# A change to a kernel

A Trainium2 kernel in raw Bass for eight cores. Each change is traced through the code before it is run; then its result is given, and at the end why.

## The inputs

From the reference program:

~~~python
D_MODEL = 1024
BATCH = 8
SEQ = 2048
DEPTH = 4
DEC_BATCH = 128
DEC_SEQ = 8
PAST_LEN = 16384
PAGE_SIZE = 128
POOL_WINDOWS = (2, 4, 8, 16)
N_POOL_GROUPS = len(POOL_WINDOWS)
POOL_GROUP_DIM = D_MODEL // 8
WIDTH_A = N_POOL_GROUPS * POOL_GROUP_DIM
POOL_BUF = max(POOL_WINDOWS) - 1
CHUNK = 128
N_SGU_HEADS = 8
SGU_HEAD_DIM = D_MODEL // N_SGU_HEADS
WIDTH_B = N_SGU_HEADS * SGU_HEAD_DIM
D_FF = 4 * D_MODEL
D_IN = WIDTH_A + 2 * WIDTH_B + 2 * D_MODEL
EPS = 1e-6
kernel_name = "pool_sgu_gated_hybrid_step"
def setup_inputs(seed: int = 0) -> dict:
    key = jax.random.key(seed)
    ks = jax.random.split(key, 24)
    f32 = jnp.float32
    def nrm(k, shape, scale):
        return jax.random.normal(k, shape, f32) * scale
    return {
        "x_prompt": nrm(ks[0], (BATCH, SEQ, D_MODEL), 1.0),
        "x_sample": nrm(ks[1], (DEC_BATCH, DEC_SEQ, D_MODEL), 1.0),
        "state_pool": nrm(ks[2], (DEPTH, DEC_BATCH, POOL_BUF, WIDTH_A), 1.0),
        "w_in": nrm(ks[3], (DEPTH, D_MODEL, D_IN), D_MODEL ** -0.5),
        "w_pool_grp": nrm(ks[4], (DEPTH, N_POOL_GROUPS, POOL_GROUP_DIM, POOL_GROUP_DIM), POOL_GROUP_DIM ** -0.5),
        "pool_scale": 1.0 + nrm(ks[5], (DEPTH, WIDTH_A), 0.1),
        "w_spatial": nrm(ks[6], (DEPTH, N_SGU_HEADS, CHUNK, CHUNK), 0.1),
        "b_spatial": 1.0 + nrm(ks[7], (DEPTH, N_SGU_HEADS, CHUNK), 0.1),
        "ln_v_g": 1.0 + nrm(ks[8], (DEPTH, WIDTH_B), 0.05),
        "ln_v_b": nrm(ks[9], (DEPTH, WIDTH_B), 0.02),
        "w_branch_a": nrm(ks[10], (DEPTH, WIDTH_A, D_MODEL), WIDTH_A ** -0.5),
        "w_branch_b": nrm(ks[11], (DEPTH, WIDTH_B, D_MODEL), WIDTH_B ** -0.5),
        "w_out": nrm(ks[12], (DEPTH, D_MODEL, D_MODEL), D_MODEL ** -0.5),
        "w_up": nrm(ks[13], (DEPTH, D_MODEL, D_FF), D_MODEL ** -0.5),
        "w_down": nrm(ks[14], (DEPTH, D_FF, D_MODEL), D_FF ** -0.5),
        "g_pre_mix": 1.0 + nrm(ks[15], (DEPTH, D_MODEL), 0.05),
        "g_post_mix": 1.0 + nrm(ks[16], (DEPTH, D_MODEL), 0.05),
        "g_pre_ffn": 1.0 + nrm(ks[17], (DEPTH, D_MODEL), 0.05),
        "g_post_ffn": 1.0 + nrm(ks[18], (DEPTH, D_MODEL), 0.05),
    }
~~~

## The kernel

This version passes the check below. Parts that the changes do not touch are left out, as marked.

~~~python
import numpy as np
from collections import deque
from contextlib import ExitStack
import concourse.bass as bass
import concourse.mybir as mybir
from concourse.bass_utils import run_bass_kernel_spmd
F32 = mybir.dt.float32
BF16 = mybir.dt.bfloat16
I32 = mybir.dt.int32
AF = mybir.ActivationFunctionType
ALU = mybir.AluOpType
D = 1024
DIN = 4608
DFF = 4096
DEPTH = 4
NCORES = 8
SEQ = 2048
EPS = 1e-6
TMAX = 768
NTOK = SEQ + 128
BLOCKS = [(0, 768, False), (768, 768, False), (1536, 512, True)]
C_A, C_U, C_V, C_GA, C_GB = 0, 512, 1536, 2560, 3584
NSLOT = 4
SLOT_ELEMS = 4096
ROT_BANKS = [0, 1, 2, 3, 4, 5]
AUX_BANKS = [6, 7]
NRING = 24
NX = 6
GRAN = 32
NSG = 5
SAME_ENGINE_SYNC = True
class Sched:
# ... lines 33 to 39 left out
        self.lw = {}
# ... lines 41 to 48 left out
    def add_sem(self, key):
        name = "s_" + "_".join(str(k) for k in (key if isinstance(key, tuple) else (key,)))
        self.sems[key] = self.es.enter_context(self.nc.semaphore(name))
        self.val[key] = 0
    def op(self, eng, reads, writes, emit, semkey=None, inc=1, extra=()):
        e = self.eng[eng]
        own = semkey if semkey is not None else eng
        deps = {}
        def add(d):
            if d is None:
                return
            k, v = d
            if k == eng and (eng == "pe" or not SAME_ENGINE_SYNC):
                return
            if deps.get(k, 0) < v:
                deps[k] = v
        for r in reads:
            add(self.lw.get(r))
        for w in writes:
            add(self.lw.get(w))
            for k, v in self.rd.get(w, {}).items():
                add((k, v))
        for d in extra:
            add(d)
        for k, v in deps.items():
            if self.seen[eng].get(k, 0) >= v:
                continue
            e.wait_ge(self.sems[k], v)
            self.seen[eng][k] = v
        inst = emit(e)
        self.val[own] += inc
        inst.then_inc(self.sems[own], inc)
        tick = (own, self.val[own])
        for w in writes:
            self.lw[w] = tick
            self.rd[w] = {}
        for r in reads:
            d = self.rd.setdefault(r, {})
            if d.get(own, 0) < tick[1]:
                d[own] = tick[1]
        return tick
    def dma(self, reads, writes, out, in_):
        i = self.ring
        self.ring = (self.ring + 1) % NRING
        key = ("d", i)
        prev = (key, self.val[key])
        return self.op("sp", reads, writes, lambda e: e.dma_start(out=out, in_=in_), semkey=key, inc=16,
                       extra=(prev,) if prev[1] > 0 else ())
    def finish(self):
        e = self.eng["sp"]
        for i in range(NRING):
            key = ("d", i)
            if self.val[key] > 0:
                e.wait_ge(self.sems[key], self.val[key])
def build():
    nc = bass.Bass("TRN2", target_bir_lowering=False)
    def din(name, shape):
        return nc.dram_tensor(name, shape, F32, kind="ExternalInput").ap()
    def dout(name, shape):
        return nc.dram_tensor(name, shape, F32, kind="ExternalOutput").ap()
# ... lines 109 to 135 left out
    with es:
        S = Sched(nc, es)
        def sb(name, shape, dt):
            return es.enter_context(nc.sbuf_tensor(name, shape, dt))
        hT = sb("hT", [128, 8, NTOK], BF16)
        R = sb("R", [128, 32 * TMAX], BF16)
        oT = sb("oT", [128, 6, 1024], F32)
# ... lines 143 to 146 left out
        wslot = [sb(f"wslot{i}", [128, SLOT_ELEMS], BF16) for i in range(NSLOT)]
        AW = 896
        LD = 16
# ... lines 150 to 178 left out
        rr = sb("rr", [128, 8], F32)
        epsq = sb("epsq", [128, 8], F32)
        nra = sb("nra", [128, 8], F32)
        nry = sb("nry", [128, 8], F32)
        nrt = sb("nrt", [128, 8], F32)
# ... lines 184 to 188 left out
        ps = [es.enter_context(nc.psum_tensor(f"ps{i}", [128, 512], F32)) for i in range(8)]
        st = {"rot": 0, "aux": 0, "sg": 0, "x": 0, "slot": 0, "alt": 0, "sqj": 0, "htok": 0}
        def nxt(name, n):
            v = st[name]
            st[name] = (v + 1) % n
            return v
        def bank():
            return ROT_BANKS[nxt("rot", len(ROT_BANKS))]
        def aux():
            return AUX_BANKS[nxt("aux", len(AUX_BANKS))]
        def alt_eng():
            st["alt"] ^= 1
            return "act" if st["alt"] else "dve"
        def copy_op(eng, reads, writes, out, in_):
            if eng == "act":
                return S.op("act", reads, writes, lambda e: e.activation(out=out, in_=in_, func=AF.Copy))
            return S.op("dve", reads, writes, lambda e: e.tensor_copy(out=out, in_=in_))
        def span(lo, hi):
            return [("R", q) for q in range(lo // GRAN, (hi + GRAN - 1) // GRAN)]
        def chunk(base, c, t0, n):
            return span(base + c * TMAX + t0, base + c * TMAX + t0 + n)
        def chunks(base, cs, t0, n):
            return [k for c in cs for k in chunk(base, c, t0, n)]
        def b3row(i, f0=0, n=1024):
            return span(O_B3 + i * 1024 + f0, O_B3 + i * 1024 + f0 + n)
        def aek(g, lo, hi):
            return span(O_AE + 2 * (g * AW + lo), O_AE + 2 * (g * AW + hi))
        def hk(t0, n):
            return [("hT", t) for t in range(t0 // 128, (t0 + n) // 128)]
        xfree = deque(range(NX))
        def xslot():
            v = xfree.popleft()
            return v, xin[v], ("xin", v)
        def xdone(slot):
            xfree.append(slot[0])
        bgq = deque()
        pace = {"rate": 0.0, "acc": 0.0}
        def set_pace(total):
            pace["rate"] = len(bgq) / total
            pace["acc"] = 0.0
        def tick(weight):
            pace["acc"] += pace["rate"] * weight
            while bgq and pace["acc"] >= 1.0:
                pace["acc"] -= 1.0
                for f in bgq.popleft():
                    f()
        def bg_step():
            for f in bgq.popleft():
                f()
        def drain_bg():
            while bgq:
                for f in bgq.popleft():
                    f()
        class Steps:
            def __init__(self):
                self.at = {}
            def add(self, step, f):
                self.at.setdefault(step, []).append(f)
            def flush(self):
                if self.at:
                    bgq.extend(self.at.get(q, []) for q in range(max(self.at) + 1))
        slab_list = deque()
        sfree = deque(range(NSLOT))
        sready = deque()
        def pump(limit=NSLOT, extra=()):
            while sfree and slab_list and limit > 0:
                limit -= 1
                src_ap, kc, ncols = slab_list.popleft()
                s = sfree.popleft()
                dst = wslot[s][:, 0:kc * ncols].rearrange("p (k n) -> p k n", k=kc)
                S.op("pool", [], [("wslot", s)], lambda e, dst=dst, src_ap=src_ap: e.dma_start(out=dst, in_=src_ap),
                     semkey=("w", s), inc=16, extra=extra)
                sready.append((s, dst))
        def take():
            return sready.popleft()
        def release(slab):
            sfree.append(slab[0])
            pump()
        def wview(w2d, c0, ncols):
            return w2d.rearrange("(k p) n -> p k n", p=128)[:, :, c0:c0 + ncols]
        def lngcol(l, c):
            return pcB[:, l * 8 + c: l * 8 + c + 1]
        def pscol(l, g):
            return pcB[:, 32 + l * 4 + g: 32 + l * 4 + g + 1]
        def x_src(tile):
            return xs if tile == 16 else xp[128 * tile:128 * (tile + 1), :]
        def x_dst(tile):
            return ys if tile == 16 else yp[128 * tile:128 * (tile + 1), :]
        def proj_group(kc, lhs_fn, rhs_fn, reads, N, b=None, start=True, stop=True):
            if b is None:
                b = bank()
            def emit(e):
                last = None
                for k in range(kc):
                    last = e.matmul(ps[b][:, 0:N], lhsT=lhs_fn(k), rhs=rhs_fn(k), start=(start and k == 0),
                                    stop=(stop and k == kc - 1))
                return last
            S.op("pe", reads, [("ps", b)], emit)
            return b
        def load_rows(which, kind, l):
            S.dma([], [("grow", which)], grow[which][:], g_all[kind][l:l + 1, :].broadcast_to([128, 1024]))
        def evict_out(b, i, half, between=None):
            q = nxt("sqj", 2)
            S.op("act", [("ps", b)], [("sqj", q), ("ssh", half, i)],
                 lambda e: e.activation(out=sqj[q][:, 0:512], in_=ps[b][:, 0:512], func=AF.Square,
                                        accum_out=ssh[half][:, i:i + 1]))
            if between is not None:
                between()
            S.op("dve", [("ps", b), ("grow", 0)], [("oT", i, half), ("ps", b)],
                 lambda e: e.tensor_tensor(out=oT[:, i, half * 512:(half + 1) * 512], in0=ps[b][:, 0:512],
                                           in1=grow[0][:, half * 512:(half + 1) * 512], op=ALU.mult))
        def sum_halves(n):
            S.op("dve", [("ssh", h, i) for h in range(2) for i in range(n)], [("ssq", i) for i in range(n)],
                 lambda e: e.tensor_tensor(out=ssq[:, 0:n], in0=ssh[0][:, 0:n], in1=ssh[1][:, 0:n], op=ALU.add))
        def square_acc(i, dst, dkey):
            q = nxt("sqj", 2)
            S.op("act", [("oT", i, 0), ("oT", i, 1)], [("sqj", q), dkey],
                 lambda e: e.activation(out=sqj[q][:, :], in_=oT[:, i, :], func=AF.Square, accum_out=dst))
        def newton(n, akeys, emit_a, dst, dkey):
            S.op("dve", akeys, ["nra"], emit_a)
            ai, ti, yi = (t[:, 0:n].bitcast(I32) for t in (nra, nrt, nry))
            a, t, y = nra[:, 0:n], nrt[:, 0:n], nry[:, 0:n]
            S.op("dve", ["nra"], ["nrt"],
                 lambda e: e.tensor_scalar(out=ti, in0=ai, scalar1=1, scalar2=None, op0=ALU.logical_shift_right))
            S.op("dve", ["nrt"], ["nry"],
                 lambda e: e.tensor_scalar(out=yi, in0=ti, scalar1=-1.0, scalar2=float(0x5f3759df), op0=ALU.mult, op1=ALU.add))
            for it in range(3):
                S.op("dve", ["nry"], ["nrt"], lambda e: e.tensor_tensor(out=t, in0=y, in1=y, op=ALU.mult))
                S.op("dve", ["nrt", "nra"], ["nrt"],
                     lambda e: e.scalar_tensor_tensor(out=t, in0=t, scalar=-0.5, in1=a, op0=ALU.mult, op1=ALU.mult))
                out, okey = (dst, dkey) if it == 2 else (y, "nry")
                S.op("dve", ["nrt", "nry"], [okey],
                     lambda e, out=out: e.scalar_tensor_tensor(out=out, in0=t, scalar=1.5, in1=y, op0=ALU.add, op1=ALU.mult))
        def rsqrt(n, corr):
            keys = [("ssq", i) for i in range(n)]
            if corr:
                newton(n, keys + ["epsq"],
                       lambda e: e.scalar_tensor_tensor(out=nra[:, 0:n], in0=ssq[:, 0:n], scalar=1.0 / 1024.0,
                                                        in1=epsq[:, 0:n], op0=ALU.mult, op1=ALU.add), rr[:, 0:n], "rr")
            else:
                newton(n, keys,
                       lambda e: e.tensor_scalar(out=nra[:, 0:n], in0=ssq[:, 0:n], scalar1=1.0 / 1024.0, scalar2=EPS,
                                                 op0=ALU.mult, op1=ALU.add), rr[:, 0:n], "rr")
        def eps_term(tiles):
            n, t0 = len(tiles), tiles[0]
            S.op("dve", [("ms", t) for t in tiles], ["epsq"],
                 lambda e: e.tensor_scalar(out=epsq[:, 0:n], in0=ms[:, t0:t0 + n], scalar1=1.0 / 1024.0, scalar2=EPS,
                                           op0=ALU.mult, op1=ALU.add))
            S.op("dve", ["epsq"], ["epsq"],
                 lambda e: e.scalar_tensor_tensor(out=epsq[:, 0:n], in0=epsq[:, 0:n], scalar=EPS, in1=epsq[:, 0:n],
                                                  op0=ALU.mult, op1=ALU.mult))
        def make_h(i, norm, qh):
            okeys = [("oT", i, 0), ("oT", i, 1)]
            if norm:
                S.op("dve", okeys + ["rr", ("grow", 1)], [("htok", qh)],
                     lambda e: e.scalar_tensor_tensor(out=htok[qh][:, :], in0=oT[:, i, :], scalar=rr[:, i:i + 1],
                                                      in1=grow[1][:], op0=ALU.mult, op1=ALU.mult))
            else:
                S.op("dve", okeys + [("grow", 1)], [("htok", qh)],
                     lambda e: e.tensor_tensor(out=htok[qh][:, :], in0=oT[:, i, :], in1=grow[1][:], op=ALU.mult))
        def trans_h(tile, qh, eng="act"):
            b = aux()
            pv = ps[b][:, :].bitcast(BF16).rearrange("p (c t) -> p c t", c=8)
            def emit(e):
                last = None
                for c in range(8):
                    last = e.transpose(out=pv[:, c, :], in_=htok[qh][:, c * 128:(c + 1) * 128], identity=ident16[:])
                return last
            S.op("pe", [("htok", qh), "ident16"], [("ps", b)], emit)
            copy_op(eng, [("ps", b)], [("hT", tile)], hT[:, :, tile * 128:(tile + 1) * 128], pv)
        def h_steps(P, at, tiles, norm, pitch):
            for i, tile in enumerate(tiles):
                q = {}
                def mk(i=i, q=q):
                    q["q"] = nxt("htok", 2)
                    make_h(i, norm, q["q"])
                P.add(at + pitch * i, mk)
                P.add(at + pitch * i + pitch, lambda tile=tile, q=q: trans_h(tile, q["q"]))
            return at + pitch * (len(tiles) - 1) + 3
        def init_steps(tiles):
            P = Steps()
            n = len(tiles)
            for i, tile in enumerate(tiles):
                P.add(i, lambda i=i, tile=tile: S.dma([], [("oT", i, 0), ("oT", i, 1)], oT[:, i, :], x_src(tile)))
                P.add(i + 5, lambda i=i: square_acc(i, ssq[:, i:i + 1], ("ssq", i)))
            P.add(n + 7, lambda: rsqrt(n, False))
            h_steps(P, n + 8, tiles, True, 1)
            P.flush()
        def post(i, tile, slot):
            S.op("dve", [("oT", i, 0), ("oT", i, 1), "rr", slot[2]], [("oT", i, 0), ("oT", i, 1)],
                 lambda e: e.scalar_tensor_tensor(out=oT[:, i, :], in0=oT[:, i, :], scalar=rr[:, i:i + 1],
                                                  in1=slot[1][:], op0=ALU.mult, op1=ALU.add))
            S.dma([("oT", i, 0), ("oT", i, 1)], [("xd", tile)], x_dst(tile), oT[:, i, :])
            xdone(slot)
        def xload(tile, first_x):
            slot = xslot()
            S.dma([] if first_x else [("xd", tile)], [slot[2]], slot[1][:], x_src(tile) if first_x else x_dst(tile))
            return slot
        def boundary_steps(l, kind, tiles, more, pre):
            n = len(tiles)
            P = Steps()
            slots = {}
            first_x = l == 0 and kind == 0
            def ld(i):
                slots[i] = xload(tiles[i], first_x)
            def stat(i):
                if kind == 0:
                    square_acc(i, ms[:, tiles[i]:tiles[i] + 1], ("ms", tiles[i]))
                else:
                    square_acc(i, ssq[:, i:i + 1], ("ssq", i))
            def start():
                sum_halves(n)
                rsqrt(n, kind == 1)
            for i in range(min(pre, n)):
                ld(i)
            if more:
                P.add(0, lambda: load_rows(1, 2 if kind == 0 else 0, l if kind == 0 else l + 1))
            if kind == 1:
                P.add(0, lambda: eps_term(tiles))
            P.add(1, start)
            p = 4
            for i in range(n):
                if i >= pre:
                    P.add(p - 4 + 2 * i, lambda i=i: ld(i))
                P.add(p + 2 * i, lambda i=i: post(i, tiles[i], slots[i]))
                if more:
                    P.add(p + 3 + 2 * i, lambda i=i: stat(i))
            if more and kind == 0:
                h_steps(P, p + 1, tiles, False, 2)
            elif more:
                e = p + 3 + 2 * (n - 1)
                P.add(e + 2, lambda: rsqrt(n, False))
                h_steps(P, e + 4, tiles, True, 2)
            P.flush()
        def prep_steps(l):
            sl = {}
            def ld_wsp():
                sl["wsp"] = xslot()
                S.dma([], [sl["wsp"][2]], sl["wsp"][1][:].rearrange("p (h s) -> p h s", h=8), w_sp[l].rearrange("h t s -> t h s"))
                sl["bsb"] = xslot()
                S.dma([], [sl["bsb"][2]], sl["bsb"][1][:], b_sp[l:l + 1, :].broadcast_to([128, 1024]))
                sl["bb"] = xslot()
                S.dma([], [sl["bb"][2]], sl["bb"][1][:], ln_b[l:l + 1, :].broadcast_to([128, 1024]))
                sl["wpg"] = xslot()
                S.dma([], [sl["wpg"][2]], sl["wpg"][1][:, 0:512].rearrange("p (g d) -> p g d", g=4), w_pg[l].rearrange("g c d -> c g d"))
            def casts():
                S.op("dve", [sl["wpg"][2]], ["wpg"],
                     lambda e: e.tensor_copy(out=wpg[:].rearrange("p g d -> p (g d)"), in_=sl["wpg"][1][:, 0:512]))
                S.op("dve", [sl["bb"][2]], ["bb16"], lambda e: e.tensor_copy(out=bb16[:], in_=sl["bb"][1][:]))
                xdone(sl["wpg"])
                xdone(sl["bb"])
            def release_stage():
                xdone(sl["wsp"])
                xdone(sl["bsb"])
            def wm(h0):
                b = aux()
                def emit(e):
                    last = None
                    for hh in range(4):
                        last = e.transpose(out=ps[b][:, hh * 128:(hh + 1) * 128],
                                           in_=sl["wsp"][1][:, (h0 + hh) * 128:(h0 + hh + 1) * 128], identity=ident[:])
                    return last
                S.op("pe", [sl["wsp"][2], "ident"], [("ps", b)], emit)
                S.op("dve", [("ps", b), "trilT"], [("WmT", h0)],
                     lambda e: e.tensor_tensor(out=WmT[:, h0:h0 + 4, :], in0=ps[b][:, :].rearrange("p (a t) -> p a t", a=4),
                                               in1=trilT[:].unsqueeze(1).broadcast_to([128, 4, 128]), op=ALU.mult))
            def ws(h0):
                b = aux()
                def emit(e):
                    last = None
                    for hh in range(4):
                        last = e.matmul(ps[b][:, hh * 128:(hh + 1) * 128], lhsT=rep16[:, :],
                                        rhs=WmT[:, h0 + hh, 0:8].unsqueeze(1).broadcast_to([128, 16, 8]), start=True, stop=True)
                    return last
                S.op("pe", [("WmT", h0), "rep16"], [("ps", b)], emit)
                S.op("dve", [("ps", b), "bmask"], [("WsT", h0)],
                     lambda e: e.tensor_tensor(out=WsT[:, h0:h0 + 4, :], in0=ps[b][:, :].rearrange("p (a t) -> p a t", a=4),
                                               in1=bmask[:].unsqueeze(1).broadcast_to([128, 4, 128]), op=ALU.mult))
            def cc(h0, samp):
                b = aux()
                Wt, wkey = (WsT, "WsT") if samp else (WmT, "WmT")
                def emit(e):
                    last = None
                    for hh in range(4):
                        last = e.matmul(ps[b][:, hh * 128:(hh + 1) * 128], lhsT=bb16[:, (h0 + hh) * 128:(h0 + hh + 1) * 128],
                                        rhs=Wt[:, h0 + hh, :], start=True, stop=True)
                    return last
                S.op("pe", [(wkey, h0), "bb16"], [("ps", b)], emit)
# ... lines 477 to 488 left out
            P = Steps()
# ... lines 490 to 499 left out
            P.add(10 if l else 7, lambda: cc(4, False))
            P.add(11 if l else 8, lambda: cc(0, True))
            P.add(12 if l else 9, lambda: cc(4, True))
            P.add(12 if l else 9, release_stage)
            P.flush()
        blk_tiles = [list(range(0, 6)), list(range(6, 12)), list(range(12, 17))]
        stg_next = deque()
        def load_state(l):
            slot = xslot()
            view = slot[1][:, :].rearrange("p (a f) -> p a f", a=2)
            for hh in range(2):
                S.dma([], [slot[2]], view[0:120, hh, :], sp_in[l, hh * 120:(hh + 1) * 120, :])
            stg_next.append(slot)
        def mix_phase(l, bi, between=None):
            p0, npr, samp = BLOCKS[bi]
            T = npr + (128 if samp else 0)
            NT = T // 128
            subs = [(0, 384), (384, T - 384)]
            SBASE = LD + npr
            H = p0
            first = l == 0 and bi == 0
            W_A, W_V, W_U, W_GA, W_GB = 1.3, 0.15, 0.15, 0.7, 1.7
            set_pace(8 * W_A + 2 * NT * W_V + 16 * W_U + 16 * W_GA + 15 * W_GB)
            vs = xslot() if samp else None
            if samp:
# ... lines 525 to 527 left out
            def v_group(slab, half, i):
                slh, svh = slab
                issamp = samp and i == NT - 1
                b = proj_group(8, lambda k: hT[:, k, H + i * 128:H + (i + 1) * 128], lambda k: svh[:, k, :],
                               [("wslot", slh)] + hk(H + i * 128, 128), 512)
                if issamp:
                    S.op("act", [("ps", b)], [vs[2]],
                         lambda e: e.activation(out=vs[1][:, half * 512:(half + 1) * 512],
                                                in_=ps[b][:, 0:512], func=AF.Gelu_apprx_tanh))
                    S.op("dve", [vs[2]], [("vstats", i, half)],
                         lambda e: e.bn_stats(out=vstats[:, i, half, :], in_=vs[1][:, half * 512:(half + 1) * 512]))
                else:
                    S.op("act", [("ps", b)], b3row(i, half * 512, 512),
                         lambda e: e.activation(out=B3[:, i, half * 512:(half + 1) * 512], in_=ps[b][:, 0:512],
                                                func=AF.Gelu_apprx_tanh))
                    S.op("dve", b3row(i, half * 512, 512), [("vstats", i, half)],
                         lambda e: e.bn_stats(out=vstats[:, i, half, :], in_=B3[:, i, half * 512:(half + 1) * 512]))
            allae = [k for g in range(4) for k in aek(g, 0, LD)]
            if bi == 0:
                S.op("dve", [], allae, lambda e: e.memset(aext[:, :, 0:LD], 0.0))
            else:
                S.op("dve", ["atail"], allae, lambda e: e.tensor_copy(out=aext[:, :, 1:LD], in_=atail[:, :, :]))
            def samp_state():
                for hh in range(2):
                    b = aux()
                    def emit(e, b=b, hh=hh):
                        last = None
                        for g in range(4):
                            last = e.transpose(out=ps[b][:, g * 128:g * 128 + 120], in_=stg[0:120, hh, g * 128:(g + 1) * 128],
                                               identity=ident[0:120, 0:120])
                        return last
                    S.op("pe", [stk, "ident"], [("ps", b)], emit)
                    for g in range(4):
# ... lines 561 to 563 left out
                        copy_op("dve", [("ps", b)], aek(g, lo, lo + 8 * 23), dst, srcp)
                S.dma([], [("sps_old", l)], sps[l, :, 0:7, :],
                      sp_in[l].rearrange("(q r) f -> q r f", r=15)[:, 8:15, :])
            anw = xslot() if samp else None
# ... lines 568 to 594 left out
                    def emit(e, b=b):
                        last = None
                        for g in range(4):
                            last = e.transpose(out=ps[b][0:15, g * 128:(g + 1) * 128], in_=aext[:, g, npr + LD - 15:npr + LD],
                                               identity=ident[:])
                        return last
# ... lines 601 to 606 left out
                    def emit2(e, b=b):
                        last = None
                        for g in range(4):
                            last = e.transpose(out=ps[b][:, g * 128:(g + 1) * 128], in_=anw[1][:, g * 128:(g + 1) * 128],
                                               identity=ident[:])
                        return last
# ... lines 613 to 622 left out
                    def E(off, length):
                        return aext[:, g, LD + c0 + off: LD + c0 + off + length]
                    def Tm(t, off, length):
                        return t[:, 15 + off: 15 + off + length]
# ... lines 627 to 630 left out
                    def E(off, length):
                        return aext[:, g, SBASE:SBASE + 368].rearrange("p (q r) -> p q r", r=23)[
                            :, :, 15 + off:15 + off + length]
                    def Tm(t, off, length):
                        return t[:, 0:368].rearrange("p (q r) -> p q r", r=23)[:, :, 15 + off:15 + off + length]
# ... lines 636 to 670 left out
            def pooling(seg):
                out = []
                for (gA, gB) in ((3, 2), (1, 0)):
                    A = pool_chain(gA, seg, tmpA[0], tmpA[1], [("tmpA", 0), ("tmpA", 1)], t3, "t3")
                    Bc = pool_chain(gB, seg, tmpB[0], tmpB[1], [("tmpB", 0), ("tmpB", 1)], t3p, "t3p")
                    for i in range(max(len(A), len(Bc))):
                        if i < len(A):
                            out.append(A[i])
                        if i < len(Bc):
                            out.append(Bc[i])
                return out
            def u_group(slab, h, n, n0, N):
                sl, sv = slab
                hh = h % 4
                b = proj_group(8, lambda k: sv[:, k, hh * 128:(hh + 1) * 128], lambda k: hT[:, k, H + n0:H + n0 + N],
                               [("wslot", sl)] + hk(H + n0, N), N)
                S.op("act", [("ps", b)], chunk(O_B0, h, n0, N),
                     lambda e: e.activation(out=B0[:, h, n0:n0 + N], in_=ps[b][:, 0:N], func=AF.Gelu_apprx_tanh))
# ... lines 689 to 702 left out
            def samp_v():
                i = NT - 1
                S.op("act", [vs[2], "vrs", "vnm"], b3row(i),
                     lambda e: e.activation(out=B3[:, i, :], in_=vs[1][:, :], func=AF.Identity,
                                            scale=vrs[:, i:i + 1], bias=vnm[:, i:i + 1]))
            def samp_out():
                i = NT - 1
                S.op("act", [vs[2], "vrs", "vnm"], [vs[2]],
                     lambda e: e.activation(out=vs[1][:, :], in_=vs[1][:, :], func=AF.Identity,
                                            scale=vrs[:, i:i + 1], bias=vnm[:, i:i + 1]))
                rows = []
                for src in (ln_g, ln_b):
                    row = xslot()
                    S.dma([], [row[2]], row[1][:], src[l:l + 1, :].broadcast_to([128, 1024]))
                    rows.append(row)
                return rows
            def samp_out2(rows):
                for row, op in zip(rows, (ALU.mult, ALU.add)):
                    S.op("dve", [vs[2], row[2]], [vs[2]],
                         lambda e, row=row, op=op: e.tensor_tensor(out=vs[1][:, :], in0=vs[1][:, :], in1=row[1][:], op=op))
                    xdone(row)
                S.dma([vs[2]], [("svs", l)], svs[l], vs[1][:, :])
                xdone(vs)
# ... lines 726 to 740 left out
            def pool_ops(k):
                for _ in range(k):
                    if pq:
                        pq.popleft()()
            for half in range(2):
                slab = take()
                for i in range(NT):
                    v_group(slab, half, i)
                    pool_ops(3 if samp else 2)
                    if half == 0 and i == 2:
                        a_outputs()
                    if first:
# ... lines 753 to 758 left out
            def wpg_stage(n, n0, N):
                for g in (3, 2, 1, 0):
                    ck = chunk(O_DT, g, n0, N)
                    b = proj_group(1, lambda k: wpg[:, g, :], lambda k: dT[:, g, n0:n0 + N], ["wpg"] + ck, N)
                    S.op("act", [("ps", b), "pcB"], ck,
                         lambda e, b=b, g=g: e.activation(out=dT[:, g, n0:n0 + N], in_=ps[b][:, 0:N], func=AF.Copy,
                                                          scale=pscol(l, g)))
            if l == 0 and bi == 0:
                while not prep_done["v"]:
                    bg_step()
                set_pace(16 * W_U + 16 * W_GA + 15 * W_GB)
            def spatial(h, n, n0, N):
                tiles = list(range(n0 // 128, (n0 + N) // 128))
                b = bank()
                h4 = (h // 4) * 4
                def emit(e):
                    last = None
                    for ti, i in enumerate(tiles):
                        Wt = WsT if (samp and i == NT - 1) else WmT
                        last = e.matmul(ps[b][:, ti * 128:(ti + 1) * 128], lhsT=B3[:, i, h * 128:(h + 1) * 128],
                                        rhs=Wt[:, h, :], start=True, stop=True)
                    return last
                S.op("pe", [k for i in tiles for k in b3row(i, h * 128, 128)] + [("WmT", h4), ("WsT", h4)], [("ps", b)], emit)
                npt = len(tiles) - (1 if (samp and tiles[-1] == NT - 1) else 0)
                if npt > 0:
                    S.op("dve", [("ps", b), ("Cm", h4), "pcB"], [("ps", b)],
                         lambda e: e.scalar_tensor_tensor(
                             out=ps[b][:, 0:npt * 128].rearrange("p (a t) -> p a t", a=npt),
                             in0=ps[b][:, 0:npt * 128].rearrange("p (a t) -> p a t", a=npt),
                             scalar=lngcol(l, h), in1=Cm[:, h, :].unsqueeze(1).broadcast_to([128, npt, 128]),
                             op0=ALU.mult, op1=ALU.add))
                if npt < len(tiles):
                    S.op("dve", [("ps", b), ("Cs", h4), "pcB"], [("ps", b)],
                         lambda e: e.scalar_tensor_tensor(
                             out=ps[b][:, npt * 128:(npt + 1) * 128], in0=ps[b][:, npt * 128:(npt + 1) * 128],
                             scalar=lngcol(l, h), in1=Cs[:, h, :], op0=ALU.mult, op1=ALU.add))
                ck = chunk(O_B0, h, n0, N)
                S.op("dve", [("ps", b)] + ck, ck,
                     lambda e: e.tensor_tensor(out=B0[:, h, n0:n0 + N], in0=B0[:, h, n0:n0 + N],
                                               in1=ps[b][:, 0:N], op=ALU.mult))
            SLAG = 10
            for idx in range(16):
# ... lines 801 to 805 left out
                if idx % 8 == 7:
                    release(slab)
                if samp and idx == SLAG - 1:
                    samp_v()
                if idx in (9, 12):
# ... lines 811 to 816 left out
            def gate(idx, key):
# ... lines 818 to 823 left out
                b = proj_group(8, lambda k: sv[:, k, jj * 128:(jj + 1) * 128], lambda k: hT[:, k, H + n0:H + n0 + N],
                               [("wslot", sl)] + hk(H + n0, N), N)
                q = nxt("sg", NSG)
                sgq[key, idx] = q
                S.op("act", [("ps", b)], [("sg", q)],
                     lambda e: e.activation(out=sgring[q][:, 0:N], in_=ps[b][:, 0:N], func=AF.Sigmoid))
                if idx % 8 == 7:
                    release(gsl[key])
            def branch_a(idx):
# ... lines 833 to 838 left out
                b = proj_group(4, lambda k: sv[:, k, j * 128:(j + 1) * 128], lambda k: dT[:, k, n0:n0 + N],
                               [("wslot", sl)] + chunks(O_DT, range(4), n0, N), N)
                S.op("dve", [("ps", b), ("sg", q)], chunk(O_AE, j, n0, N),
                     lambda e: e.tensor_tensor(out=B2[:, j, n0:n0 + N], in0=ps[b][:, 0:N], in1=sgring[q][:, 0:N], op=ALU.mult))
                if idx == 15:
                    release(gsl["ba"])
            def branch_b(idx):
# ... lines 846 to 852 left out
                b = proj_group(8, lambda k: sv[:, k, jj * 128:(jj + 1) * 128], lambda k: B0[:, k, n0:n0 + N],
                               [("wslot", sl)] + chunks(O_B0, range(8), n0, N), N)
                S.op("dve", [("ps", b), ("sg", q)], [("ps", b)],
                     lambda e: e.tensor_tensor(out=ps[b][:, 0:N], in0=ps[b][:, 0:N], in1=sgring[q][:, 0:N], op=ALU.mult))
                ck = chunk(O_AE, j, n0, N)
                S.op("dve", [("ps", b)] + ck, ck,
# ... lines 859 to 862 left out
            for idx in range(18):
# ... lines 864 to 868 left out
                if idx >= 2:
                    branch_a(idx - 2)
                    tick(W_GA)
                if samp and idx == 2:
                    rows = samp_out()
            for idx in range(18):
                if idx < 16:
                    gate(idx, "b")
                if idx >= 2:
                    branch_b(idx - 2)
                    tick(W_GB)
                if samp and idx == 4:
                    samp_out2(rows)
            drain_bg()
            if bi == 1:
                load_state(l)
            for half in range(2):
                slab = take()
                sl, sv = slab
                for i in range(NT):
                    b = proj_group(8, lambda k: B2[:, k, i * 128:(i + 1) * 128], lambda k: sv[:, k, :],
                                   [("wslot", sl)] + chunks(O_AE, range(8), i * 128, 128), 512)
                    evict_out(b, i, half)
                release(slab)
        def ffn_phase(l, bi):
            p0, npr, samp = BLOCKS[bi]
            T = npr + (128 if samp else 0)
            NT = T // 128
            subs = [(0, 384), (384, T - 384)]
            H = p0
            final = l == DEPTH - 1 and bi == 2
            tiles = blk_tiles[bi]
            set_pace(64 + 3 * NT * 1.35 - 3)
            for s8 in range(8):
                slab = take()
                sl, sv = slab
                for jj in range(4):
                    j = s8 * 4 + jj
                    for n, (n0, N) in enumerate(subs):
                        b = proj_group(8, lambda k: sv[:, k, jj * 128:(jj + 1) * 128], lambda k: hT[:, k, H + n0:H + n0 + N],
                                       [("wslot", sl)] + hk(H + n0, N), N)
                        ck = chunk(0, j, n0, N)
                        S.op("act", [("ps", b)], ck,
                             lambda e: e.activation(out=fT[:, j, n0:n0 + N], in_=ps[b][:, 0:N], func=AF.Relu))
                        S.op("dve", ck, ck,
                             lambda e: e.tensor_tensor(out=fT[:, j, n0:n0 + N], in0=fT[:, j, n0:n0 + N],
                                                       in1=fT[:, j, n0:n0 + N], op=ALU.mult))
                        tick(1.0)
                release(slab)
                if s8 == 0:
                    load_rows(0, 3, l)
            xs_slots = {}
            def finish_scale(i):
                S.op("dve", [("ssh", 0, i), ("ssh", 1, i)], [("fs", i)],
                     lambda e: e.tensor_tensor(out=ssq[:, i:i + 1], in0=ssh[0][:, i:i + 1], in1=ssh[1][:, i:i + 1], op=ALU.add))
                S.op("dve", [("fs", i), "epsq"], [("fs", i)],
                     lambda e: e.scalar_tensor_tensor(out=rr[:, i:i + 1], in0=ssq[:, i:i + 1], scalar=1.0 / 1024.0,
                                                      in1=epsq[:, i:i + 1], op0=ALU.mult, op1=ALU.add))
                S.op("act", [("fs", i)], [("fs", i)],
                     lambda e: e.activation(out=rr[:, i:i + 1], in_=rr[:, i:i + 1], func=AF.Ln))
                S.op("act", [("fs", i)], [("fs", i), "rr"],
                     lambda e: e.activation(out=rr[:, i:i + 1], in_=rr[:, i:i + 1], func=AF.Exp, scale=-0.5))
            for half in range(2):
                banks = [bank() for _ in range(NT)]
                for ks in range(4):
                    slab = take()
                    sl, sv = slab
                    if half == 0 and ks == 3:
                        drain_bg()
                        if final:
                            eps_term(tiles)
                            for i in range(NT):
                                xs_slots[i] = xload(tiles[i], False)
                    for i in range(NT):
                        proj_group(8, lambda k: fT[:, ks * 8 + k, i * 128:(i + 1) * 128], lambda k: sv[:, k, :],
                                   [("wslot", sl)] + chunks(0, range(ks * 8, ks * 8 + 8), i * 128, 128), 512,
                                   b=banks[i], start=(ks == 0), stop=(ks == 3))
                        if half == 0 and ks < 3:
                            tick(1.35)
                        if ks == 3:
                            if final and half == 1:
                                evict_out(banks[i], i, half, lambda: finish_scale(i))
                                if i > 0:
                                    post(i - 1, tiles[i - 1], xs_slots[i - 1])
                            else:
                                evict_out(banks[i], i, half)
                    release(slab)
            if final:
                post(NT - 1, tiles[NT - 1], xs_slots[NT - 1])
        for l in range(DEPTH):
            w_in_l = w_in[l]
            for bi in range(3):
                for c0 in (C_A, C_V, C_V + 512, C_U, C_U + 512, C_GA):
                    slab_list.append((wview(w_in_l, c0, 512), 8, 512))
                slab_list.append((wview(w_ba[l], 0, 1024), 4, 1024))
                slab_list.append((wview(w_in_l, C_GA + 512, 512), 8, 512))
                for half in range(2):
                    slab_list.append((wview(w_in_l, C_GB + 512 * half, 512), 8, 512))
                    slab_list.append((wview(w_bb[l], 512 * half, 512), 8, 512))
                for half in range(2):
                    slab_list.append((wview(w_out[l], 512 * half, 512), 8, 512))
            for bi in range(3):
                for s8 in range(8):
                    slab_list.append((wview(w_up[l], 512 * s8, 512), 8, 512))
                for half in range(2):
                    for ks in range(4):
                        slab_list.append((wview(w_down[l, 1024 * ks:1024 * (ks + 1), :], 512 * half, 512), 8, 512))
        S.dma([], [("oT", 0, 0), ("oT", 0, 1)], oT[:, 0, :], x_src(0))
        S.dma([], ["ident"], ident[:], c_ident)
        load_rows(1, 0, 0)
        for i in range(1, 6):
            S.dma([], [("oT", i, 0), ("oT", i, 1)], oT[:, i, :], x_src(i))
        pump(1, (S.lw[("oT", 0, 0)],))
        pump(NSLOT, (S.lw[("oT", 5, 0)],))
        S.op("dve", ["ident"], ["ident16"], lambda e: e.tensor_copy(out=ident16[:], in_=ident[:]))
        def first_scale(i):
            square_acc(i, ssq[:, i:i + 1], ("ssq", i))
            S.op("act", [("ssq", i)], [("fs", i)], lambda e: e.activation(out=rr[:, i:i + 1], in_=ssq[:, i:i + 1], func=AF.Ln,
                                                                         bias=EPS, scale=1.0 / 1024.0))
            S.op("act", [("fs", i)], [("fs", i), "rr"],
                 lambda e: e.activation(out=rr[:, i:i + 1], in_=rr[:, i:i + 1], func=AF.Exp, scale=-0.5))
        def first_h(i):
            q = nxt("htok", 2)
            okeys = [("oT", i, 0), ("oT", i, 1)]
            S.op("dve", okeys + [("fs", i), ("grow", 1)], [("htok", q)],
                 lambda e: e.scalar_tensor_tensor(out=htok[q][:, :], in0=oT[:, i, :], scalar=rr[:, i:i + 1],
                                                  in1=grow[1][:], op0=ALU.mult, op1=ALU.mult))
            trans_h(i, q, "dve")
        for i in range(6):
            first_scale(i)
        for i in range(3):
            first_h(i)
        def second_part():
            for i in range(3, 6):
                first_h(i)
        S.dma([], ["trilT"], trilT[:], c_tril)
        S.dma([], ["bmask"], bmask[:], c_bmask)
        S.dma([], ["invcnt"], invcnt[:].rearrange("p g w -> p (g w)"), c_invcnt)
        rp_slot = xslot()
        _, rp, rpk = rp_slot
        S.dma([], [rpk], rp[:, 0:128], c_rep)
        S.op("dve", [rpk], ["rep16"], lambda e: e.tensor_copy(out=rep16[:], in_=rp[:, 0:128]))
        xdone(rp_slot)
        pst_slot = xslot()
        _, pst, pstk = pst_slot
        S.dma([], [pstk], pst[0:32, 0:128], ln_g.rearrange("l (c p) -> (l c) p", p=128))
        S.dma([], [pstk], pst[32:48, 0:128], pool_scale.rearrange("l (c p) -> (l c) p", p=128))
        prep_done = {"v": False}
        def pcb():
            b = aux()
            S.op("pe", [pstk, "ident"], [("ps", b)],
                 lambda e: e.transpose(out=ps[b][:, 0:48], in_=pst[0:48, 0:128], identity=ident[0:48, 0:48]))
            S.op("dve", [("ps", b)], ["pcB"], lambda e: e.tensor_copy(out=pcB[:], in_=ps[b][:, 0:48]))
            xdone(pst_slot)
        def mark():
            prep_done["v"] = True
        bgq.append([pcb])
        prep_steps(0)
        bgq.append([mark])
        init_steps(blk_tiles[1])
        init_steps(blk_tiles[2])
        for l in range(DEPTH):
            for bi in range(3):
                mix_phase(l, bi, second_part if l == 0 and bi == 0 else None)
                boundary_steps(l, 0, blk_tiles[bi], True, 2 if bi == 1 else 5)
            for bi in range(3):
                if bi == 0 and l + 1 < DEPTH:
                    prep_steps(l + 1)
                ffn_phase(l, bi)
                if l < DEPTH - 1 or bi < 2:
                    boundary_steps(l, 1, blk_tiles[bi], l < DEPTH - 1, 5)
        drain_bg()
        S.finish()
    return nc
_CONSTS = None
def _consts():
    global _CONSTS
    if _CONSTS is None:
        ident = np.eye(128, dtype=np.float32)
        s = np.arange(128)
        tril = (s[:, None] <= s[None, :]).astype(np.float32)
        bmask = ((s[:, None] // 8) == (s[None, :] // 8)).astype(np.float32)
        rep = np.zeros((128, 128), np.float32)
        rep[s % 8, s] = 1.0
        inv = np.zeros((4, 15), np.float32)
        for g, w in enumerate((2, 4, 8, 16)):
            for pos in range(15):
                inv[g, pos] = 1.0 / min(w, pos + 1)
        invcnt = np.ascontiguousarray(np.broadcast_to(inv.reshape(1, 60), (128, 60)))
        _CONSTS = dict(c_ident=ident, c_tril=tril, c_bmask=bmask, c_rep=rep, c_invcnt=invcnt)
    return _CONSTS
_NC = None
def kernel(x_prompt, x_sample, state_pool, w_in, w_pool_grp, pool_scale, w_spatial, b_spatial,
           ln_v_g, ln_v_b, w_branch_a, w_branch_b, w_out, w_up, w_down,
           g_pre_mix, g_post_mix, g_pre_ffn, g_post_ffn):
    global _NC
    f = lambda a: np.ascontiguousarray(np.asarray(a, dtype=np.float32))
    if _NC is None:
        _NC = build()
    nc = _NC
    x_prompt = f(x_prompt); x_sample = f(x_sample); state_pool = f(state_pool)
    shared = dict(w_in=f(w_in), w_pg=f(w_pool_grp), pool_scale=f(pool_scale), w_sp=f(w_spatial),
                  b_sp=f(b_spatial).reshape(DEPTH, 1024), ln_g=f(ln_v_g), ln_b=f(ln_v_b), w_ba=f(w_branch_a),
                  w_bb=f(w_branch_b), w_out=f(w_out), w_up=f(w_up), w_down=f(w_down), g_pre_mix=f(g_pre_mix),
                  g_post_mix=f(g_post_mix), g_pre_ffn=f(g_pre_ffn), g_post_ffn=f(g_post_ffn))
    shared.update(_consts())
    in_maps = []
    for c in range(NCORES):
        m = dict(shared)
        m["xp"] = x_prompt[c]
        m["xs"] = np.ascontiguousarray(x_sample[16 * c:16 * (c + 1)].reshape(128, D))
        m["sp"] = np.ascontiguousarray(state_pool[:, 16 * c:16 * (c + 1)].reshape(DEPTH, 240, 512))
        in_maps.append(m)
    res = run_bass_kernel_spmd(nc, in_maps, core_ids=list(range(NCORES)))
    r = res.results
    y_prompt = np.stack([r[c]["yp"] for c in range(NCORES)], axis=0)
# ... lines 1085 to 1091 left out
~~~

## The check

Each version is built for the chip and then run in the instruction-level simulator with its race detector on. The run must end, and the outputs must be finite and agree with the reference within bounds. A version can fail by a data race, a semaphore race, a deadlock, NaN or inf, wrong values, a read of memory that it has not written, or a refusal by the build. The simulator fills memory that was never written with NaN and refuses most reads of bytes that still belong to an earlier tile.

## Change 1, to the kernel above

~~~diff
--- before.py
+++ after.py
@@ -372,7 +372,7 @@
                 P.add(i, lambda i=i, tile=tile: S.dma([], [("oT", i, 0), ("oT", i, 1)], oT[:, i, :], x_src(tile)))
                 P.add(i + 5, lambda i=i: square_acc(i, ssq[:, i:i + 1], ("ssq", i)))
             P.add(n + 7, lambda: rsqrt(n, False))
-            h_steps(P, n + 8, tiles, True, 1)
+            h_steps(P, n + 8, tiles, True, 2)
             P.flush()
         def post(i, tile, slot):
             S.op("dve", [("oT", i, 0), ("oT", i, 1), "rr", slot[2]], [("oT", i, 0), ("oT", i, 1)],
@@ -924,10 +924,22 @@
                 S.op("dve", [("fs", i), "epsq"], [("fs", i)],
                      lambda e: e.scalar_tensor_tensor(out=rr[:, i:i + 1], in0=ssq[:, i:i + 1], scalar=1.0 / 1024.0,
                                                       in1=epsq[:, i:i + 1], op0=ALU.mult, op1=ALU.add))
+            def finish_tile(i):
+                slot = xs_slots[i]
                 S.op("act", [("fs", i)], [("fs", i)],
                      lambda e: e.activation(out=rr[:, i:i + 1], in_=rr[:, i:i + 1], func=AF.Ln))
-                S.op("act", [("fs", i)], [("fs", i), "rr"],
+                S.op("act", [("fs", i)], [("fs", i)],
                      lambda e: e.activation(out=rr[:, i:i + 1], in_=rr[:, i:i + 1], func=AF.Exp, scale=-0.5))
+                for half in range(2):
+                    c0 = half * 512
+                    S.op("pool" if half == 0 and i < NT - 1 else "dve", [("oT", i, half), ("fs", i), slot[2]], [("oT", i, half)],
+                         lambda e: e.scalar_tensor_tensor(out=oT[:, i, c0:c0 + 512], in0=oT[:, i, c0:c0 + 512],
+                                                          scalar=rr[:, i:i + 1], in1=slot[1][:, c0:c0 + 512],
+                                                          op0=ALU.mult, op1=ALU.add))
+                    S.dma([("oT", i, half)], [("xd", tiles[i], half)], x_dst(tiles[i])[:, c0:c0 + 512], oT[:, i, c0:c0 + 512])
+            if final:
+                S.op("dve", [], ["nra"], lambda e: e.memset(nra[:, :], 1.0))
+                S.op("act", ["nra"], ["nrt"], lambda e: e.activation(out=nrt[:, :], in_=nra[:, :], func=AF.Ln))
             for half in range(2):
                 banks = [bank() for _ in range(NT)]
                 for ks in range(4):
@@ -949,12 +961,12 @@
                             if final and half == 1:
                                 evict_out(banks[i], i, half, lambda: finish_scale(i))
                                 if i > 0:
-                                    post(i - 1, tiles[i - 1], xs_slots[i - 1])
+                                    finish_tile(i - 1)
                             else:
                                 evict_out(banks[i], i, half)
                     release(slab)
             if final:
-                post(NT - 1, tiles[NT - 1], xs_slots[NT - 1])
+                finish_tile(NT - 1)
         for l in range(DEPTH):
             w_in_l = w_in[l]
             for bi in range(3):
@@ -973,12 +985,18 @@
                 for half in range(2):
                     for ks in range(4):
                         slab_list.append((wview(w_down[l, 1024 * ks:1024 * (ks + 1), :], 512 * half, 512), 8, 512))
-        S.dma([], [("oT", 0, 0), ("oT", 0, 1)], oT[:, 0, :], x_src(0))
+        def first_x(i, after=()):
+            S.dma(list(after), [("oT", i, 0), ("oT", i, 1)], oT[:, i, :], x_src(i))
+        S.op("dve", [], ["nra"], lambda e: e.memset(nra[:, :], 1.0))
+        S.op("act", ["nra"], ["nrt"], lambda e: e.activation(out=nrt[:, :], in_=nra[:, :], func=AF.Ln))
+        first_x(0)
+        load_rows(1, 0, 0)
         S.dma([], ["ident"], ident[:], c_ident)
-        load_rows(1, 0, 0)
-        for i in range(1, 6):
-            S.dma([], [("oT", i, 0), ("oT", i, 1)], oT[:, i, :], x_src(i))
-        pump(1, (S.lw[("oT", 0, 0)],))
+        first_x(1)
+        first_x(2)
+        pump(1, (S.lw[("oT", 1, 0)],))
+        for i in range(3, 6):
+            first_x(i, [("wslot", 0)])
         pump(NSLOT, (S.lw[("oT", 5, 0)],))
         S.op("dve", ["ident"], ["ident16"], lambda e: e.tensor_copy(out=ident16[:], in_=ident[:]))
         def first_scale(i):
@@ -1030,7 +1048,7 @@
         for l in range(DEPTH):
             for bi in range(3):
                 mix_phase(l, bi, second_part if l == 0 and bi == 0 else None)
-                boundary_steps(l, 0, blk_tiles[bi], True, 2 if bi == 1 else 5)
+                boundary_steps(l, 0, blk_tiles[bi], True, 2 if bi > 0 else 5)
             for bi in range(3):
                 if bi == 0 and l + 1 < DEPTH:
                     prep_steps(l + 1)
~~~

### Trace

1. The diff, in order.
 - `init_steps`: `h_steps` pitch 1 becomes 2 (`oT`, `htok`, `hT`, AUX banks, length of `bgq`).
 - `finish_scale` loses Ln and Exp. The new `finish_tile` holds them, then two 512-column `scalar_tensor_tensor` ops (half 0 on "pool" for i < 4, otherwise "dve") and two DMAs with keys `("xd", tile, half)`.
 - `if final:` adds a memset of `nra` and a Ln into `nrt`.
 - Both `post` calls of the last block become `finish_tile`.
 - Startup: the same memset and Ln pair, reordered loads, `first_x(3..5)` with read key `("wslot", 0)`, and the first `pump` tied to `oT` 1.
 - `boundary_steps` kind 0: preload is 2 for bi = 2 as well.

2. Pitch 2. For n = 6, `at` = 14: mk(0) at step 14, trans(0) at 16, mk(1) at 16, and so on to mk(5) at 24 and trans(5) at 26. `trans_h` of tile i is added before mk(i+1), so `htok` 0 and 1 alternate with keys. `rsqrt` at 13 precedes mk(0). For n = 5 the last step is 23.

3. Does the longer queue overtake `second_part`? `bgq` holds pcb, ten prep steps (0 to 9) and mark = 12 entries, then 27 + 24 = 51, in all 63. The pace total is 10.4 + 1.8 + 2.4 + 11.2 + 25.5 = 51.3, so the rate is 1.23 (formerly 52/51.3). Eight A ticks of 1.3 would pop at most 12 entries. The DMA into `oT[3]` is entry 16. `first_h(3..5)` makes the `hT` tiles that the second sub of the A stage reads. The exact call of `between` is left out, but even by the end of the A stage at most 12 entries can have gone. Prep leads the queue, and `drain_bg()` closes the remainder before `evict_out` touches `oT`.

4. Startup order. SP issues x0, row, ident, x1, x2. `pump(1, (lw[oT 1],))` takes slot 0 (`sfree` = 0,1,2,3): Pool waits for x1, then loads with `("w",0)` going to 16. SP then meets `first_x(3, [("wslot",0)])`, which waits `("w",0) >= 16`. Could SP and Pool wait on each other? Pool needs only x1, issued earlier on SP, so the chain is x1, slab 0, x3. The second `pump` finds three free slots and waits for x5, also free of any cycle. The value 16 is the full DMA increment, which the Trainium skill's DMA page names as the sign that all data has landed. The next write of `wslot` 0 waits for the recorded `("d",k)` readers, which finish early.

5. Name check. `first_x` is now a function in `build`; `boundary_steps` assigns its own local `first_x` and `xload` has a parameter of that name. No clash. `slab_list` is filled before the `pump`.

6. Warm-up ops. `nra[:, :]` is fully written to 1.0 before Ln reads it, and Ln(1) = 0 is finite. `nrt` is not consumed from there: `newton` rewrites it. In the final block the pair sits between background steps. Can it split a Newton chain? `newton` emits all its ops within one call of `rsqrt`, so the pair falls before or after it. The next `newton` writing `nra` waits for the ACT reader through `rd`, and writing `nrt` waits for the ACT tick.

7. Last block, i = 0, half 1. `evict_out`: Square on ACT, `finish_scale(0)` on DVE (ssq, then rr[:,0] under `("fs",0)`), DVE eviction to `("oT",0,1)`. Trip i = 1 does the same, then `finish_tile(0)`: Ln and Exp on ACT wait on `("fs",0)`; Pool waits for `("oT",0,0)`, `("fs",0)` and the slot; DVE takes half 1. The last trip, i = 4, has both halves on DVE. Lambdas see `c0` and `half` at once because `S.op` calls `emit` immediately.

8. Is dropping key "rr" from Exp a lost wait? Earlier readers of `rr` are DVE `post` ops drained at half 0, ks 3. Exp waits for a DVE tick of `finish_scale`, later on the same DVE queue, which is strict FIFO; each column's next DVE writer, the second op of `finish_scale`, itself waits for the DVE tick of the first through `("fs", i)`, and that tick comes after those posts. No later op of the last block reads "rr". Pool reads column i while DVE writes column i+1: different bytes.

9. Pool operands: `oT`, `rr` and `xin` are all fp32 in SBUF with no PSUM among them, so the Pool ban on PSUM is not touched. Each Q7 core works on its own partitions, written by DVE, ACT or DMA with semaphore waits. `self.val["pool"]` and its semaphore would be made in `__init__`, partly left out; that can not be settled here. "pool" is already an engine of `S.op`, used with `semkey`. The Trainium skill does not say whether Pool refuses this fused op.

10. DRAM keys. `("xd", tile, half)` does not match `("xd", tile)`, so the store no longer waits directly on `xload`'s read. Could it overwrite rows still being read? Both halves' arithmetic reads `slot[2]`, hence waits for the load's full 16, and each store waits for its own arithmetic through `("oT", i, half)`. That `xload` itself waited for the older store of the tile. WAR and WAW are ordered transitively. `S.finish()` waits on every ring semaphore, which covers the new stores.

11. Slots. The final block loads 5 of 6 slots after `drain_bg()` has returned the earlier ones. `finish_tile` has no `xdone`, but no `xslot` call follows.

12. Preload 2 for bi = 2. p = 4: post(0) at step 4 is added before ld(2) at step 4; post(1) and ld(3) at 6; post(2) and ld(4) at 8. At most two slots are out, fewer than the former five. `prep_steps(l+1)` queues behind them and takes four. Late loads read `x_src` for l = 0 or `x_dst` under `("xd", tile)`, before that tile's post rewrites it. `drain_bg` in `ffn_phase(l, 0)` ends this queue before kind 1 preloads five.

13. Half evictions: the Square reads `ps[b]`, and the DVE op writes key `("ps", b)`, so it waits for that read. No new PSUM access appears.

14. Weighing. No printed line leads to a race, cycle or wrong value. The riskiest new access is Pool's in-place update of `oT[:, i, 0:512]` with its store; waits on `("oT", i, 0)`, `("fs", i)` and `slot[2]`, then the store's wait on Pool's tick, close it. The remaining doubt is the unseen "pool" semaphore and Pool's acceptance of the fused op. The forecast is a pass.

Verdict before the run: it passes the check (chance of passing: 83 in 100).

### Result

The version was refused by the build.

~~~text
ValueError: I-41258: Engine Pool is invalid for TensorScalarPtr instruction. Must be DVE. A scalar_tensor_tensor runs only on the Vector engine (DVE), and the compiler refuses the program. Use nc.vector.scalar_tensor_tensor
  line 964, in ffn_phase: finish_tile(i - 1)
  line 935, in finish_tile: S.op("pool" if half == 0 and i < NT - 1 else "dve", [("oT", i, half), ("fs", i), slot[2]], [("oT", i, half)],
  line 78, in op: inst = emit(e)
  line 936, in <lambda>: lambda e: e.scalar_tensor_tensor(out=oT[:, i, c0:c0 + 512], in0=oT[:, i, c0:c0 + 512],
~~~

## Trying a fix

The build stops in the emit call of `op`, reached from `finish_tile(i - 1)`: engine Pool is invalid for the instruction of `scalar_tensor_tensor`, which must be DVE. In the last block, on trip `i = 1` of half 1, `finish_tile(0)` starts with half 0. There `half == 0 and i < NT - 1` is 0 < 4, so the added expression picks "pool" and hands the Pool engine to the lambda. Tiles 0 to 3 would all do so. Step 9 doubted this operation but did not settle it. The repair must issue the fused operation on DVE for both halves. Naming "dve" suffices; splitting it for Pool would add an operation and lean on a Pool semaphore in left-out lines. No other printed fused operation names another engine.

~~~diff
--- before.py
+++ after.py
@@ -933,5 +933,5 @@
                 for half in range(2):
                     c0 = half * 512
-                    S.op("pool" if half == 0 and i < NT - 1 else "dve", [("oT", i, half), ("fs", i), slot[2]], [("oT", i, half)],
+                    S.op("dve", [("oT", i, half), ("fs", i), slot[2]], [("oT", i, half)],
                          lambda e: e.scalar_tensor_tensor(out=oT[:, i, c0:c0 + 512], in0=oT[:, i, c0:c0 + 512],
                                                           scalar=rr[:, i:i + 1], in1=slot[1][:, c0:c0 + 512],
~~~

Both halves now use the engine that the removed `post` used, with unchanged operands and keys. DVE waits for Exp through `("fs", i)` and for the load through `slot[2]`; each half store waits for its own DVE tick. The Pool semaphore is no longer needed here. No storage or slot count grows. The remaining risk is a second fault hidden by the refusal, in the startup order, the longer queue or the dropped `"rr"` key; the printed waits appear to cover these. Chance of passing: 90 in 100.

The patched version passed the check.

The run confirms that this engine choice was what the build refused, and that the rest of change 1 passes with it mended; the patched version was not run on a chip. It cures the fault: the refused instruction no longer exists. It gives up one part of the change, the half-0 updates of tiles 0 to 3 on Pool beside DVE. That left-out lines hold a Pool semaphore is a guess. The function `post` is not removed, as the try puts it: change 1 removes only its two calls in the last block, and `boundary_steps` still uses it.

## Why change 1 failed

An engine takes only the instructions that it has, whatever the operands. The deciding rule comes from the message: "A scalar_tensor_tensor runs only on the Vector engine (DVE)". It is applied when `inst = emit(e)` builds the instruction, before any wait or data matters. Before the change the last block did this arithmetic in `post`, whose `S.op("dve", ...)` kept it on the right engine.

On a chip. The build refuses this version, so no program exists and nothing reaches a chip.

The trace in hindsight. Step 9 checked dtype and memory, and left open whether Pool has the instruction at all. Step 14 went wrong: it named this doubt and still forecast a pass. Step 7 has a slip that decided nothing: on trip `i = 4` the loop calls `finish_tile(3)`, whose half 0 is on "pool"; the call with both halves on "dve" is `finish_tile(NT - 1)`, after the loops. The printed code gave a strong hint, though not the rule: each `scalar_tensor_tensor` of the kernel before the change that is printed sits on "dve", and the only printed "pool" use of `S.op` there is `dma_start` in `pump`, so this was the first compute op on that engine in the printed code.

Step 3 rests on the place where `second_part` is called, which is left out, as the step itself says; its `drain_bg()` remark concerns only the later `evict_out`. Its total of 63 entries rests on ten prep steps, 0 to 9, the last being `P.add(12 if l else 9, release_stage)`; it agrees with the printed steps, while what lines 490 to 499 add is left out. The conclusion of step 8 about the dropped "rr" key stands: the patched version keeps that key dropped and passed the check. Its remark on Pool reads no longer applies there, since both halves now run on DVE.

To carry over. When a change moves an instruction to another engine, check that this engine has that very instruction, apart from operand dtype and memory. A fused `scalar_tensor_tensor` belongs on DVE; a Pool version would have to be built from instructions that Pool has.
